# A change to a kernel

A Trainium2 kernel in raw Bass for eight cores. Each change is traced through the code before it is run; then its result is given, and at the end why.

## The inputs

From the reference program:

~~~python
D_MODEL = 1024
BATCH = 16
SEQ = 2048
DEPTH = 1
RET_HEADS = 4
RET_DK = 128
RET_DV = 256
RET_CHUNK = 128
NSA_HEADS = 8
NSA_KV_GROUPS = 2
NSA_GROUP_HEADS = NSA_HEADS // NSA_KV_GROUPS
NSA_DK = 64
CMP_BLOCK = 32
CMP_STRIDE = 16
CMP_HIDDEN = 256
SEL_BLOCK = 64
SEL_TOPK = 8
WINDOW = 512
D_FF = 2816
CONV_W = 3
EPS = 1e-6
NEG = -1e30
FORCE = 1e9
IN_SIZES = (RET_HEADS * RET_DK, RET_HEADS * RET_DK, RET_HEADS * RET_DV, RET_HEADS * RET_DV,
            NSA_HEADS * NSA_DK,
            NSA_KV_GROUPS * NSA_DK, NSA_KV_GROUPS * NSA_DK, NSA_KV_GROUPS * NSA_DK,
            NSA_KV_GROUPS * NSA_DK, NSA_KV_GROUPS * NSA_DK, NSA_KV_GROUPS * NSA_DK,
            3 * NSA_HEADS, D_MODEL, D_MODEL)
N_IN = sum(IN_SIZES)
def setup_inputs(seed: int = 0) -> dict:
    key = jax.random.key(seed)
    ks = jax.random.split(key, 24)
    f32 = jnp.float32
    def nrm(k, shape, fan_in):
        return jax.random.normal(k, shape, f32) * (fan_in ** -0.5)
    def gain(k, shape):
        return 1.0 + 0.01 * jax.random.normal(k, shape, f32)
    L = DEPTH
    return {
        "x": jax.random.normal(ks[0], (BATCH, SEQ, D_MODEL), f32),
        "norm_mix": gain(ks[1], (L, D_MODEL)),
        "w_in": nrm(ks[2], (L, D_MODEL, N_IN), D_MODEL),
        "ret_gn_g": gain(ks[3], (L, RET_HEADS * RET_DV)),
        "cmp_pos_k": 0.02 * jax.random.normal(ks[4], (L, CMP_BLOCK, NSA_DK), f32),
        "cmp_w1_k": nrm(ks[5], (L, CMP_BLOCK * NSA_DK, CMP_HIDDEN), CMP_BLOCK * NSA_DK),
        "cmp_b1_k": 0.01 * jax.random.normal(ks[6], (L, CMP_HIDDEN), f32),
        "cmp_w2_k": nrm(ks[7], (L, CMP_HIDDEN, NSA_DK), CMP_HIDDEN),
        "cmp_pos_v": 0.02 * jax.random.normal(ks[8], (L, CMP_BLOCK, NSA_DK), f32),
        "cmp_w1_v": nrm(ks[9], (L, CMP_BLOCK * NSA_DK, CMP_HIDDEN), CMP_BLOCK * NSA_DK),
        "cmp_b1_v": 0.01 * jax.random.normal(ks[10], (L, CMP_HIDDEN), f32),
        "cmp_w2_v": nrm(ks[11], (L, CMP_HIDDEN, NSA_DK), CMP_HIDDEN),
        "w_ret_o": nrm(ks[12], (L, RET_HEADS * RET_DV, D_MODEL), RET_HEADS * RET_DV),
        "w_nsa_o": nrm(ks[13], (L, NSA_HEADS * NSA_DK, D_MODEL), NSA_HEADS * NSA_DK),
        "w_out": nrm(ks[14], (L, D_MODEL, D_MODEL), D_MODEL),
        "norm_ffn": gain(ks[15], (L, D_MODEL)),
        "w_up": nrm(ks[16], (L, D_MODEL, 2 * D_FF), D_MODEL),
        "conv_w": nrm(ks[17], (L, CONV_W, D_FF), CONV_W),
        "conv_b": 0.01 * jax.random.normal(ks[18], (L, D_FF), f32),
        "w_down": nrm(ks[19], (L, D_FF, D_MODEL), D_FF),
        "norm_final": gain(ks[20], (D_MODEL,)),
    }
~~~

## The kernel

This version passes the check below. Parts that the changes do not touch are left out, as marked.

~~~python
import contextlib
import numpy as np
import ml_dtypes
import concourse.bass as bass
import concourse.mybir as mybir
from concourse.bass_utils import run_bass_kernel_spmd
F32 = mybir.dt.float32
BF16 = mybir.dt.bfloat16
ALU = mybir.AluOpType
AF = mybir.ActivationFunctionType
AXX = mybir.AxisListType.X
S_LEN = 2048
D = 1024
DFF = 2816
NFC = DFF // 128
# ... lines 16 to 19 left out
TT = 256
NSEQ = 2
NTOK = NSEQ * S_LEN
NTL = NTOK // TT
TPS = S_LEN // TT
class Lane:
    def __init__(self, eng, own=None):
# ... lines 27 to 30 left out
    def wait_ge(self, sem, value):
        if value > self.seen.get(sem.name, 0):
            self.seen[sem.name] = value
            self.e.wait_ge(sem, value)
# ... lines 35 to 38 left out
def ordinals(order, *kinds):
    out = {}
    for lab in order:
        if lab[0] in kinds:
            out[lab] = len(out) + 1
    return out
def running(order, kinds, of):
    out = [0]
    for lab in order:
        if lab[0] in kinds:
            out.append(out[-1] + of.get(lab[0], 0))
    return out
def make_consts():
    c = {}
    bf = ml_dtypes.bfloat16
# ... lines 54 to 74 left out
    c["c_qaug"] = qaug.reshape(2 * 4, 4 * S_LEN).astype(bf)
    kaug = np.stack([t // 128, t % 128, np.ones(S_LEN), np.ones(S_LEN)]).astype(np.float64)
    c["c_kaug"] = kaug.astype(bf)
    pc = 16 * np.arange(127) + 31
    caug = np.stack([pc // 128, pc % 128, np.ones(127), np.ones(127)]).astype(np.float64)
    c["c_caug"] = caug.astype(bf)
# ... lines 81 to 87 stand in the diff
    cur = tt // 64
    jj = np.arange(32)
    force = (jj[None, None, :] == 0) | (jj[None, None, :] == cur[:, :, None]) | (jj[None, None, :] == cur[:, :, None] - 1)
    fut = jj[None, None, :] > cur[:, :, None]
    Bm = 1e9 * force - 1e9 * fut
    c["c_impB"] = np.ascontiguousarray(Bm.transpose(1, 0, 2).reshape(128, 16 * 32)).astype(bf)
    cs = 16 * np.arange(127)
    js = 64 * np.arange(32)
    ovl = ((cs[:, None] < js[None, :] + 64) & (cs[:, None] + 32 > js[None, :])).astype(f)
    c["c_ovl"] = np.concatenate([np.full((127, 1), 2.0, f), ovl], axis=1).astype(bf)
    return c
class Prog:
# ... lines 100 to 103 left out
    def din(self, name, shape, dt=F32):
        self.in_names.append(name)
        return self.nc.dram_tensor(name, list(shape), dt, kind="ExternalInput").ap()
    def sb(self, name, shape, dt):
        self.uid += 1
        return self.st.enter_context(self.nc.sbuf_tensor(f"s{self.uid}_{name}", list(shape), dt))
    def sem(self, name):
        return self.sst.enter_context(self.nc.semaphore(name))
    def build(self):
# ... lines 113 to 131 left out
        self.cd = {}
# ... lines 133 to 139 left out
        self.hT_scr = nc.dram_tensor("hT_scr", [128, 8, NTOK], BF16, kind="Internal").ap()
        self.wup_scr = nc.dram_tensor("wup_scr", [NFC, 128, 2048], BF16, kind="Internal").ap()
# ... lines 142 to 146 left out
        self.wgb_scr = nc.dram_tensor("wgb_scr", [128, 8192], BF16, kind="Internal").ap()
        self.wout_scr = nc.dram_tensor("wout_scr", [128, 8192], BF16, kind="Internal").ap()
        self.vs_scr = nc.dram_tensor("vs_scr", [128, NTOK // 128, 130], BF16, kind="Internal").ap()
        self.vw_scr = nc.dram_tensor("vw_scr", [128, NTOK // 128, 130], BF16, kind="Internal").ap()
        with contextlib.ExitStack() as st, contextlib.ExitStack() as sst:
            self.st, self.sst = st, sst
            self.banks = [st.enter_context(nc.psum_tensor(f"psf{i}", [128, 512], F32)) for i in range(7)]
# ... lines 154 to 167 left out
            self.s_wf = [self.sem(f"wf{j}") for j in range(22)]
# ... lines 169 to 192 left out
        self.xn = [self.sb(f"xn{i}", [128, D], BF16) for i in range(n)]
# ... lines 194 to 218 left out
    def pass_a(self):
        nc = self.nc
        ident, psb, banks = self.ident, self.psb, self.banks
        xt, xn, ss, junk, mhalf = self.xt, self.xn, self.ss, self.junk, self.mhalf
        lg = np.log1p(-np.exp2(-5.0 - np.arange(4, dtype=np.float64)))
        decay = [float(np.exp(lg[h] * 128)) for h in range(4)]
        gen = banks[0:3]
# ... lines 226 to 235 left out
        hTs = [self.sb(f"hTA{b}", [128, 8, TT], BF16) for b in range(2)]
# ... lines 237 to 247 left out
        maT = self.sb("maT", [128, 8, TT], BF16)
# ... lines 249 to 251 left out
        on = self.sb("on4", [128, D], F32)
# ... lines 253 to 260 left out
        def project(t):
            out = [("tr", t, 0), ("tr", t, 1)]
            out += [("q", t, 0), ("k", t, 0), ("q", t, 1), ("k", t, 1)]
            out += [("v", t, 0, 0), ("v", t, 0, 1), ("zt", t, 0), ("g", t, 0, 0), ("g", t, 0, 1)]
            out += [("v", t, 1, 0), ("v", t, 1, 1), ("zt", t, 1), ("g", t, 1, 0), ("g", t, 1, 1)]
            return out
        order = [("sq", k // 2, k % 2) for k in range(4)]
        halves = [project(t) for t in range(2)]
        for t in range(2):
            order += [("xn", t, 0), ("xn", t, 1)] + halves[t][0:6]
        for half in halves:
            order += half[6:9] + half[11:14]
        for half in halves:
            order += half[9:11] + half[14:16]
        for t in range(NTL):
            fill = []
# ... lines 277 to 288 stand in the diff
            core = []
            for c in range(2):
                core += [("inner", t, c), ("mix", t, c), ("kv", t, c, 0), ("kv", t, c, 1), ("norm", t, c)]
            n = 0
            for i, lab in enumerate(core):
                order.append(lab)
                upto = ((i + 1) * len(fill) + len(core) - 1) // len(core)
                order += fill[n:upto]
                n = max(n, upto)
        t = NTL - 1
# ... lines 299 to 316 left out
        s_gen, s_ga, s_gd = self.sem("r_gen"), self.sem("r_ga"), self.sem("r_gd")
# ... lines 318 to 323 left out
        s_st, s_h, s_kv = self.sem("r_st"), [self.sem(f"r_h{i}") for i in range(2)], [self.sem(f"r_kv{i}") for i in range(2)]
        def pe_body(eng):
            pe = Lane(eng)
            def gen_bank(lab):
                i = gi[lab]
                if i > 3:
                    pe.wait_ge(s_ga, gen_act[i - 3])
                    pe.wait_ge(s_gd, gen_dve[i - 3])
# ... lines 332 to 338 left out
            for lab in order:
# ... lines 340 to 376 left out
                elif kind in ("ga", "ya"):
                    cc = lab[2]
# ... lines 379 to 473 left out
        def act_body(eng):
            act = Lane(eng, s_act)
            for lab in order:
# ... lines 477 to 510 left out
                elif kind == "ga":
                    cc = lab[2]
# ... lines 513 to 556 left out
        def dve_body(eng):
# ... lines 558 to 565 left out
            for lab in order:
# ... lines 567 to 649 left out
                elif kind == "ya":
                    cc = lab[2]
# ... lines 652 to 708 left out
        def sp_body(eng):
            sp = Lane(eng)
# ... lines 711 to 775 left out
    def b_order(self):
# ... lines 777 to 780 left out
        order, fin, free = [], {}, {"SP": 0.0, "PE": 0.0, "ACT": 0.0, "DVE": 0.0, "POOL": 0.0}
        waiting = []
# ... lines 783 to 799 left out
        def ready_at(item):
            lab, us, follow, group, others = item
# ... lines 802 to 808 left out
        def take(item):
            lab, us, follow, group, others = item
# ... lines 811 to 819 left out
        def run(main, begin, end):
# ... lines 821 to 823 left out
            while any(s for k in kinds for s in k):
# ... lines 825 to 836 left out
                else:
                    nxt = [max([0.0] + [fin[f] for f in w[3]]) for w in waiting if all(f in fin for f in w[3])]
# ... lines 839 to 846 left out
        def pairs_of(n):
            out = []
            for p in self.pairs[n]:
# ... lines 850 to 855 left out
                prev = [("X",) + self.plist[m - 3]] if m >= 3 else []
# ... lines 857 to 889 left out
        def group(name, pieces, us, follow, engine, ev, ev_us, more=()):
            out = []
            for i in range(pieces):
                lab = name + (i,)
                last = i == pieces - 1
                others = [(ev, engine, ev_us, [lab])] + list(more) if last else []
                out.append((lab, us, follow if i == 0 else [], (name, ev), others))
            return out
        def prologue(n):
            q = []
            for rr in range(2):
                ev = self.qev(n, rr)
                q += group(("q", n, rr), 2, 0.87, [], "ACT" if ev[0] == "qea" else "DVE", ev, 1.3)
            out = [q]
            for sub in range(2):
                k = (n, sub)
                old = (n, 0) if sub else (n - 1, 1)
                two = (n - 1, sub)
                s = []
                for g in range(2):
                    ring = [("c_po",) + two + (0,)] if n else []
                    s += group(("c_score",) + k + (g,), 1, 0.22, [self.qev(n, 0), self.qev(n, 1)] + ring, "ACT", ("c_exp",) + k + (g,), 0.6,
                               [(("c_mask",) + k, "DVE", 0.75, [("c_exp",) + k + (0,), ("c_exp",) + k + (1,)])] if g else [])
                s += group(("c_pi",) + k, 1, 0.3, [("c_mask",) + k], "DVE", ("c_imp",) + k, 1.0)
                s += group(("c_po",) + k, 1, 0.3, [("c_mask",) + k], "DVE", ("c_o",) + k, 1.0,
                           [(("c_top",) + k, "DVE", 2.0, [("c_imp",) + k, ("c_o",) + k])])
# ... lines 916 to 936 stand in the diff
        run([], prologue(0), [])
        for n in range(NTL):
            waiting.append((("ldm", n), "SP", 0.0, [("wo", n - 1, 1, 1, 1)] if n >= 1 else []))
            for sub in range(2):
                waiting.append((("ldx", n, sub), "SP", 0.0, [("woev", n - 1, sub, 0), ("woev", n - 1, sub, 1)] if n >= 1 else []))
            if n >= 1 and n + 1 < NTL:
# ... lines 943 to 951 stand in the diff
        return order
    def pass_b(self):
# ... lines 954 to 956 left out
        scb, gen, acc = self.banks[0:3], self.banks[3:6], [self.banks[6], self.bank7]
# ... lines 958 to 961 left out
        KST = [[self.KV0[:, g * S_LEN:(g + 1) * S_LEN] for g in range(2)], [self.sb(f"KST1{g}", [128, S_LEN], BF16) for g in range(2)]]
        KWT = [[self.KV0[:, (2 + g) * S_LEN:(3 + g) * S_LEN] for g in range(2)], [self.sb(f"KWT1{g}", [128, S_LEN], BF16) for g in range(2)]]
        VS1 = [self.sb(f"VS1{s}", [128, 16, 2, 65], BF16) for s in range(NSEQ)]
        VW1 = [self.sb(f"VW1{s}", [128, 16, 2, 65], BF16) for s in range(NSEQ)]
        wgb = self.sb("wgb", [128, 8, D], BF16)
        wout = self.sb("wout", [128, 8, D], BF16)
        w2 = self.w2s
        xt = [self.sb(f"xt{i}", [128, D], F32) for i in range(2)]
        cmask = self.sb("cmask", [128, 2048], BF16)
# ... lines 971 to 973 left out
        hTs = [self.sb(f"hTB_{b}", [128, 8, TT], BF16) for b in range(3)]
        QTs = [[self.sb(f"QT{b}{g}", [128, 4, TT], BF16) for g in range(2)] for b in range(2)]
        maT = self.sb("maTN", [128, 8, TT], BF16)
        nso = self.sb("nso", [128, 2, 512], BF16)
        noT = self.sb("noT", [128, 4, TT], BF16)
        SELB = [self.sb(f"SELB{i}", [128, 96], BF16) for i in range(2)]
# ... lines 980 to 982 left out
        rdc = [self.sb(f"rdc{i}", [128, 16], F32) for i in range(2)]
        rdd = [self.sb(f"rdd{i}", [128, 4], F32) for i in range(4)]
# ... lines 985 to 992 stand in the diff
            out = []
            for sub in range(2):
# ... lines 995 to 1000 left out
            self.pairs.append(out)
        order = self.b_order()
        pi = ordinals(order, "A")
        xi = ordinals(order, "X")
# ... lines 1005 to 1007 left out
        mi = ordinals(order, "B")
        GEN = {"q": 2, "gb": 2, "wo": 2, "no": 1, "otr": 1, "c_score": 1, "c_pi": 1, "c_po": 1, "c_selT": 1}
        gs, ge = {}, {}
        for lab in order:
            if lab[0] in GEN:
                if lab[-1] == 0:
                    gs[lab[:-1]] = len(gs) + 1
                if lab[-1] == GEN[lab[0]] - 1:
                    ge[lab[:-1]] = len(ge) + 1
        g_list = list(gs)
        reader = {"c_score": "c_exp", "c_pi": "c_imp", "c_po": "c_o", "c_selT": "c_sel", "gb": "gbev", "no": "noev", "wo": "woev", "otr": "otrev"}
        ga = ordinals(order, "c_exp", "qea", "gbev")
# ... lines 1020 to 1037 stand in the diff
        s_cm, s_ct = self.sem("a_cm"), self.sem("a_ct")
        s_sc, s_exp, s_mask, s_pv = self.sem("a_sc"), self.sem("a_exp"), self.sem("a_mask"), self.sem("a_pv")
        s_fin, s_add, s_nso, s_mer = self.sem("a_fin"), self.sem("a_add"), self.sem("a_nso"), self.sem("a_mer")
        s_o = [self.sem(f"a_o{i}") for i in range(2)]
        def pe_body(eng):
            pe = Lane(eng)
            def gen_bank(g):
                i = gs[g]
                if i > 3:
                    was = g_list[i - 4]
                    ev = self.qev(*was[1:]) if was[0] == "q" else (reader[was[0]],) + was[1:]
                    if ev in ga:
                        pe.wait_ge(s_ga, ga[ev])
                    else:
                        pe.wait_ge(s_gd, gd[ev])
                return gen[(i - 1) % 3]
            def q_ready(n):
                pe.wait_ge(s_qa[n % 2], 64 * (n // 2 + 1))
                for rr in range(2):
                    ev = self.qev(n, rr)
                    if ev in ga:
# ... lines 1059 to 1065 stand in the diff
                g_id = lab[:-1]
                if kind == "q":
                    rr, dr = lab[2], lab[3]
                    bank = gen_bank(g_id)
                    pe.wait_ge(self.s_wn, 32)
                    pe.wait_ge(s_h[n % 3], 32 * (n // 3 + 1))
                    for kc in range(8):
                        ins = eng.matmul(bank[:, dr * TT:(dr + 1) * TT], lhsT=wnq[:, kc, 2 * rr + dr, :, :].rearrange("p g d -> p (g d)"), rhs=hTs[n % 3][:, kc, :],
                                         start=(kc == 0), stop=(kc == 7))
                    if dr == 1:
                        ins.then_inc(s_gen, 1)
# ... lines 1077 to 1083 stand in the diff
                        ins.then_inc(s_gen, 1)
                elif kind == "c_score":
                    sub, g = lab[2], lab[3]
# ... lines 1087 to 1090 left out
                    eng.matmul(bank[0:nb, :].rearrange("p (r t) -> p r t", r=4), lhsT=KCM[s][g][0:KD[g], 0:nb],
                               rhs=QTs[b][g][0:KD[g], :, sub * 128:(sub + 1) * 128], start=True, stop=True).then_inc(s_gen, 1)
# ... lines 1093 to 1105 left out
                elif kind == "c_selT":
# ... lines 1107 to 1109 left out
                    eng.matmul(bank[0:96, 0:128], lhsT=SELB[sub][:, :], rhs=ident[:, :], start=True, stop=True).then_inc(s_gen, 1)
                elif kind == "A":
# ... lines 1112 to 1118 left out
                    pe.wait_ge(s_gd, gd[("c_sel", n, sub)])
                    pe.wait_ge(s_exp, p - 3)
                    eng.matmul(scb[(p - 1) % 3][:, :].rearrange("p (r t) -> p r t", r=4), lhsT=KT[0:KD[g], j * 128:(j + 1) * 128],
                               rhs=QTs[b][g][0:KD[g], :, sub * 128:(sub + 1) * 128], start=True, stop=True).then_inc(s_sc, 1)
# ... lines 1123 to 1145 left out
                elif kind == "no":
                    cc = lab[2]
                    bank = gen_bank(g_id)
                    pe.wait_ge(s_gd, gd[("otrev", n, 0)])
                    pe.wait_ge(s_gd, gd[("otrev", n, 1)])
                    for dc in range(2):
                        for k4 in range(4):
                            ins = eng.matmul(bank[:, dc * TT:(dc + 1) * TT], lhsT=wno[:, k4, (cc + dc) * 128:(cc + dc + 1) * 128], rhs=noT[:, k4, :], start=(k4 == 0), stop=(k4 == 3))
                    ins.then_inc(s_gen, 1)
# ... lines 1155 to 1161 stand in the diff
                    if piece == 1:
                        ins.then_inc(s_gen, 1)
        def act_body(eng):
            act = Lane(eng, s_act)
            for lab in order:
                kind, n = lab[0], lab[1]
                if kind == "c_exp":
# ... lines 1169 to 1171 left out
                    act.wait_ge(s_gen, ge[src])
                    if n >= 1:
                        act.wait_ge(s_gen, ge[("c_pi", n - 1, sub)])
                        act.wait_ge(s_gen, ge[("c_po", n - 1, sub)])
                    eng.activation(out=cpe[sub][0:nb, g, :], in_=gen[(gs[src] - 1) % 3][0:nb, :], func=AF.Exp, scale=0.125).then_inc(s_ga, 1)
                elif kind == "qea":
                    rr = lab[2]
                    src = ("q", n, rr)
                    bank = gen[(gs[src] - 1) % 3]
                    act.wait_ge(s_gen, ge[src])
                    if n >= 2:
                        act.wait_ge(s_sc, last_pair[n - 2])
                    for g in range(2):
# ... lines 1185 to 1194 stand in the diff
                    if p > 7:
                        act.wait_ge(s_pv, vi[("C",) + self.plist[p - 8]])
                    eng.activation(out=pe_[(p - 1) % 7][:], in_=scb[(p - 1) % 3][:, :], func=AF.Exp, scale=0.125).then_inc(s_exp, 1)
        def dve_body(eng):
# ... lines 1199 to 1208 stand in the diff
            for lab in order:
                kind, n = lab[0], lab[1]
                b = n % 2
                if kind == "qev":
                    rr = lab[2]
                    src = ("q", n, rr)
                    bank = gen[(gs[src] - 1) % 3]
                    dve.wait_ge(s_gen, ge[src])
                    if n >= 2:
                        dve.wait_ge(s_sc, last_pair[n - 2])
                    for g in range(2):
                        ins = eng.tensor_copy(out=QTs[b][g][QROW[g], 2 * rr:2 * rr + 2, :], in_=bank[QROW[g], :].rearrange("p (a n) -> p a n", a=2))
                    ins.then_inc(s_gd, 1)
                elif kind == "c_mask":
# ... lines 1223 to 1226 left out
                    dve.wait_ge(s_c, 64)
                    for g in range(2):
                        dve.wait_ge(s_ga, ga[("c_exp", n, sub, g)])
                    eng.tensor_tensor(out=pe3, in0=pe3, in1=cmask[0:nb, i * 128:(i + 1) * 128].unsqueeze(1).to_broadcast([nb, 8, 128]), op=ALU.mult).then_inc(s_cm, 1)
                elif kind == "c_imp":
# ... lines 1232 to 1234 left out
                    dve.wait_ge(s_gen, ge[src])
                    if n >= 1:
                        dve.wait_ge(s_gd, gd[("c_o", n - 1, sub)])
# ... lines 1238 to 1240 left out
                    eng.tensor_tensor(out=it8[sub][:], in0=bank3[:, :, 1:33], in1=rdc[sub][:, 0:8].unsqueeze(2).to_broadcast([128, 8, 32]), op=ALU.mult).then_inc(s_gd, 1)
                elif kind == "c_o":
# ... lines 1243 to 1246 left out
                    dve.wait_ge(s_gen, ge[src])
                    if n >= 2:
                        dve.wait_ge(s_nso, nsi[("nso", n - 2, sub)])
                    eng.tensor_tensor(out=ONSs[b][sub][:], in0=bank3, in1=rdc[sub][:, 8:16].unsqueeze(2).to_broadcast([128, 8, 64]), op=ALU.mult).then_inc(s_gd, 1)
                elif kind == "c_top":
# ... lines 1252 to 1254 left out
                    dve.wait_ge(s_gd, gd[("c_imp", n, sub)])
                    if n >= 1:
                        dve.wait_ge(s_gen, ge[("c_selT", n - 1, sub)])
# ... lines 1258 to 1265 left out
                elif kind == "c_sel":
                    sub = lab[2]
                    src = ("c_selT",) + lab[1:]
                    dve.wait_ge(s_gen, ge[src])
                    for g in range(2):
                        ins = eng.tensor_copy(out=QTs[b][g][SROW[g], :, sub * 128:(sub + 1) * 128], in_=gen[(gs[src] - 1) % 3][SROW[g], 0:128].unsqueeze(1).to_broadcast([32, 4, 128]))
                    ins.then_inc(s_gd, 1)
# ... lines 1273 to 1293 left out
                elif kind == "otrev":
                    sub = lab[2]
                    src = ("otr", n, sub)
                    dve.wait_ge(s_gen, ge[src])
                    if n >= 1:
                        dve.wait_ge(s_gen, ge[("no", n - 1, 6)])
# ... lines 1300 to 1310 stand in the diff
                    src = ("wo", n, sub, half)
                    k = 2 * n + sub
                    xs = xt[k % 2][:, half * 512:(half + 1) * 512]
                    dve.wait_ge(s_gen, ge[src])
                    dve.wait_ge(s_x[k % 2], 16 * (k // 2 + 1))
                    eng.tensor_tensor(out=xs, in0=xs, in1=gen[(gs[src] - 1) % 3][:, :], op=ALU.add).then_inc(s_gd, 1)
        def pool_body(eng):
            pool = Lane(eng, s_pool)
            pool.settle(eng.memset(KWT[0][0][64:96, :], 0.0))
            pool.settle(eng.memset(KST[0][1][32:64, :], 0.0))
            eng.memset(KWT[0][1][0:64, :], 0.0).then_inc(s_kz[0], 1)
            for lab in order:
                kind, n = lab[0], lab[1]
                b = n % 2
                if kind == "S":
# ... lines 1326 to 1329 left out
                    pool.wait_ge(s_gd, gd[("c_o", n, sub)])
                    pool.wait_ge(s_add, si[lab] - 1)
                    eng.tensor_tensor(out=dst, in0=dst, in1=ft[(d - 1) % 2][:], op=ALU.add).then_inc(s_add, 1)
                elif kind == "nso":
                    sub = lab[2]
                    pool.wait_ge(s_add, si[("S", n, sub, 1, 1)])
                    if n >= 1:
                        pool.wait_ge(s_gen, ge[("otr", n - 1, sub)])
# ... lines 1338 to 1347 stand in the diff
                src = self.k_scr.rearrange("p k n -> k p n")[d, g * 64:(g + 1) * 64, :]
                eng.dma_start(out=KT[s][g][QROW[g], :], in_=src[:, s * S_LEN:(s + 1) * S_LEN]).then_inc(s_ks[s], 16)
                if KT is KST:
                    eng.dma_start(out=KT[s][g][SROW[g], :], in_=self.cd["c_ehot"]).then_inc(s_ks[s], 16)
            def load_values(s, V, scr):
                eng.dma_start(out=V[s][:].rearrange("p k g d -> p k (g d)"), in_=scr[:, s * 16:(s + 1) * 16, :]).then_inc(s_ks[s], 16)
            def halves(dst, scr, n, sem):
                for sub in range(2):
                    c0 = self.at(n, sub)[2] * 128
                    eng.dma_start(out=dst[:, :, sub * 128:(sub + 1) * 128], in_=scr[:, :, c0:c0 + 128]).then_inc(sem, 16)
            def positions(n):
                for sub in range(2):
                    c0 = self.at(n, sub)[1] * 128
# ... lines 1361 to 1388 stand in the diff
                    r0 = self.at(n, sub)[2] * 128
                    sp.wait_ge(s_o[sub], 16 * n)
                    eng.dma_start(out=xt[sub][:], in_=self.x[r0:r0 + 128, :]).then_inc(s_x[sub], 16)
                elif kind == "ldm":
                    if n >= 1:
                        sp.wait_ge(s_gen, ge[("wo", n - 1, 1, 1)])
                    halves(maT, self.mav, n, s_m)
                elif kind == "ldh" and n >= 2:
                    if n >= 3:
# ... lines 1398 to 1406 stand in the diff
                    r0 = self.at(n, sub)[2] * 128
                    if gd[lab] == max(gd[("woev", n, sub, h)] for h in range(2)):
                        sp.wait_ge(s_gd, gd[lab])
                        eng.dma_start(out=self.x1_scr[r0:r0 + 128, :], in_=xt[sub][:]).then_inc(s_o[sub], 16)
            for k in range(2):
                sp.wait_ge(s_o[k], 16 * NTL)
# ... lines 1413 to 1418 left out
    def pass_f(self):
        nc = self.nc
        ident, psb, banks = self.ident, self.psb, self.banks
        xt, xn, ss, junk = self.xt, self.xn, self.ss, self.junk
        mhalf = self.mhalf
        wupB = self.sb("wupB", [128, 6, 2048], BF16)
        wups = self.wups + [wupB[:, i, :] for i in range(6)]
# ... lines 1426 to 1432 left out
        hTs = [self.sb(f"hTF{b}", [128, 8, TT], BF16) for b in range(2)]
# ... lines 1434 to 1438 left out
        order = [("sq", 0, 0), ("sq", 0, 1), ("xn", 0, 0), ("tr", 0, 0), ("xn", 0, 1), ("tr", 0, 1)]
# ... lines 1440 to 1465 left out
        for lab in order:
# ... lines 1467 to 1472 left out
        for lab in order:
# ... lines 1474 to 1484 left out
        s_c, s_g = self.sem("f_c"), self.sem("f_g")
# ... lines 1486 to 1528 left out
        def act_body(eng):
            act = Lane(eng, s_act)
            for lab in order:
                kind, t = lab[0], lab[1]
                if kind == "sq":
# ... lines 1534 to 1536 left out
                    eng.activation(out=junk[:], in_=xt[k % 4][:], func=AF.Square, scale=1.0 / 32, accum_out=ss[k % 4][:]).then_inc(s_sq, 1)
                elif kind == "tr":
                    sub = lab[2]
                    act.wait_ge(s_tr, ti[lab])
                    if t >= 2:
                        act.wait_ge(s_b, ui[("up", t - 2, NFC - 1)])
                    eng.copy(out=hTs[t % 2][:, :, sub * 128:(sub + 1) * 128], in_=psb[:].rearrange("p (k j) -> p k j", k=8)).then_inc(s_psb, 1)
                elif kind == "conv":
                    fc = lab[2]
                    pa = banks[bank_of[("a", t, fc)] % 7]
                    act.wait_ge(s_c, 48)
# ... lines 1548 to 1556 left out
                    eng.activation(out=t1r[(xi[lab] - 1) % 3][:], in_=pa[:, 2:2 + TT], func=AF.Copy, scale=cw[:, fc * 3 + 2:fc * 3 + 3]).then_inc(s_t1, 1)
# ... lines 1558 to 1564 left out
                elif kind == "fsq":
# ... lines 1566 to 1569 left out
                    eng.activation(out=junk[:], in_=xt[k % 4][:], func=AF.Square, scale=1.0 / 32, accum_out=fss[k % 2][:]).then_inc(s_sq, 1)
# ... lines 1571 to 1579 left out
        def dve_body(eng):
            dve = Lane(eng, s_dve)
            for lab in order:
                kind, t = lab[0], lab[1]
                if kind == "xn":
                    k = 2 * t + lab[2]
                    dve.wait_ge(s_g, 16)
                    dve.wait_ge(s_rs, pi[("sq", t, lab[2])])
                    if k >= 3:
                        dve.wait_ge(s_tr, ti[("tr", (k - 3) // 2, (k - 3) % 2)])
                    eng.scalar_tensor_tensor(out=xn[k % 3][:], in0=xt[k % 4][:], scalar=ss[k % 4][:, 0:1], in1=gff[:], op0=ALU.mult, op1=ALU.mult).then_inc(s_xn, 1)
                elif kind == "conv":
# ... lines 1592 to 1594 left out
                    dve.wait_ge(s_c, 48)
                    dve.wait_ge(s_t1, xi[lab])
                    dve.settle(eng.scalar_tensor_tensor(out=t1[:], in0=pa[:, 1:1 + TT], scalar=cw[:, fc * 3 + 1:fc * 3 + 2], in1=t1[:], op0=ALU.mult, op1=ALU.add))
                    eng.scalar_tensor_tensor(out=t1[:], in0=pa[:, 0:TT], scalar=cw[:, fc * 3:fc * 3 + 1], in1=t1[:], op0=ALU.mult, op1=ALU.add).then_inc(s_rd, 1)
                elif kind == "glu":
# ... lines 1600 to 1604 left out
                    eng.tensor_tensor(out=uT[:, fc, :], in0=ger[(m - 1) % 2][:], in1=banks[bank_of[("b", t, fc)] % 7][:, 0:TT], op=ALU.mult).then_inc(s_rd, 1)
                elif kind == "down":
# ... lines 1607 to 1609 left out
                    eng.tensor_tensor(out=xs, in0=xs, in1=banks[bank_of[lab] % 7][:, :], op=ALU.add).then_inc(s_rd, 1)
                elif kind == "fin":
                    k = 2 * t + lab[2]
                    dve.wait_ge(s_rs, pi[("fsq", t, lab[2])])
                    dve.wait_ge(s_o[k % 2], 16 * (k // 2))
# ... lines 1615 to 1626 stand in the diff
                f1 = min(NFC, 4 * i + 4)
# ... lines 1628 to 1634 stand in the diff
                elif kind == "fin":
                    k = 2 * t + lab[2]
                    sp.wait_ge(s_ob, k + 1)
                    eng.dma_start(out=self.out[k * 128:(k + 1) * 128, :], in_=osb[k % 2][:]).then_inc(s_o[k % 2], 16)
            for i in range(2):
                sp.wait_ge(s_o[i], 16 * NTL)
# ... lines 1641 to 1692 left out
~~~

## The check

Each version is built for the chip and then run in the instruction-level simulator with its race detector on. The run must end, and the outputs must be finite and agree with the reference within bounds. A version can fail by a data race, a semaphore race, a deadlock, NaN or inf, wrong values, a read of memory that it has not written, or a refusal by the build. The simulator fills memory that was never written with NaN and refuses most reads of bytes that still belong to an earlier tile. The race detector takes semaphore waits and drains, with what follows from them, as order. Queue order serves between TensorE's matmuls and transposes, except in the row-tile case below; on another engine it does not order a compute instruction's write after an earlier compute instruction's read, whatever the distance. It also counts as data races, when nothing orders them, two engines on one PSUM bank and 32-partition quadrant, reads included; two matmuls from different row tiles of one tiling mode into one bank and quadrant; and two Pool instructions in which different Q7 cores both read or both write the same 16 partitions, the cores being counted from each operand's start partition. A wait on an engine's compute instruction covers its earlier compute instructions. Most reads of SBUF or PSUM bytes last written under another tensor's name are refused, padding included.

## Change 1, to the kernel above

~~~diff
--- before.py
+++ after.py
@@ -81,7 +81,8 @@
     c["c_ehot"] = (-30000.0 * (np.arange(32)[:, None] == (t[None, :] // 64))).astype(f).astype(bf)
     tt = (128 * np.arange(16)[:, None] + np.arange(128)[None, :])
     cm = (pc[:, None, None] <= tt[None, :, :]).astype(f)
-    c["c_cmask"] = np.ascontiguousarray(cm.reshape(127, 16 * 128)).astype(bf)
+    c["c_cmask"] = np.zeros((128, 16 * 128), bf)
+    c["c_cmask"][0:127] = cm.reshape(127, 16 * 128).astype(bf)
     kb = np.arange(128)
     c["c_caus"] = (kb[:, None] <= kb[None, :]).astype(f).astype(bf)
     c["c_far"] = (kb[:, None] > kb[None, :]).astype(f).astype(bf)
@@ -277,12 +278,12 @@
             if 1 <= t < NTL - 1:
                 fill += [("sq", t + 1, 0), ("sq", t + 1, 1)]
             fill += [("key", t, 0), ("val", t, 0), ("val", t, 1)]
+            new = project(t + 1) if 1 <= t < NTL - 1 else []
+            if new:
+                fill += [("xn", t + 1, 0), ("xn", t + 1, 1)]
             if t >= 1:
                 fill += [("rot", t - 1, 1)]
             fill += [("key", t, 1)]
-            new = project(t + 1) if 1 <= t < NTL - 1 else []
-            if new:
-                fill += [("xn", t + 1, 0), ("xn", t + 1, 1)]
             ya = [("ya", t - 1, cc) for cc in range(4)] if t >= 1 else []
             fill += ya[0:1] + new[0:1] + ya[1:3] + new[1:2] + ya[3:4] + [("ga", t, 0)] + new[2:] + [("ga", t, 1)]
             fill += [("rot", t, 0), ("ga", t, 2), ("ga", t, 3)]
@@ -916,21 +917,23 @@
                 s += group(("c_selT",) + k, 1, 0.06, [("c_top",) + k], "DVE", ("c_sel",) + k, 1.4)
                 out.append(s)
             return out
+        def gates(n):
+            gb = []
+            for cc in range(0, 8, 2):
+                prev = [("merge", n - 1, cc)] if n else []
+                gb += group(("gb", n, cc), 2, 0.87, prev, "ACT", ("gbev", n, cc), 0.6)
+            return gb
         def epilogue(n):
             e = []
             for sub in range(2):
                 e += group(("otr", n, sub), 1, 0.22, [("nso", n, sub)], "DVE", ("otrev", n, sub), 0.69)
-            gb = []
-            for cc in range(0, 8, 2):
-                prev = [("noev", n, cc - 4)] if cc >= 4 else []
-                gb += group(("gb", n, cc), 2, 0.87, prev, "ACT", ("gbev", n, cc), 0.6)
             for cc in range(0, 8, 2):
                 e += group(("no", n, cc), 1, 0.87, [("otrev", n, 0), ("otrev", n, 1), ("gbev", n, cc)], "DVE", ("noev", n, cc), 0.69,
                            [(("merge", n, cc), "POOL", 1.17, [("noev", n, cc)])])
             for sub in range(2):
                 for half in range(2):
                     e += group(("wo", n, sub, half), 2, 0.86, [("merge", n, 6)], "DVE", ("woev", n, sub, half), 0.69)
-            return [gb, e]
+            return [e]
         self.plist, self.dlist, pending = [], [], []
         self.left, self.first, self.last = {}, {}, {}
         order += [("ldh", 0), ("ldq", 0), ("ldh", 1), ("ldq", 1)]
@@ -943,9 +946,12 @@
                 waiting.append((("ldq", n + 1), "SP", 0.0, [("A",) + p for p in self.pairs[n - 1]]))
             if n + 2 < NTL:
                 waiting.append((("ldh", n + 2), "SP", 0.0, [("gb", n - 1, 6, 1), ("q", n - 1, 1, 1)] if n >= 1 else []))
-            begin, end = prologue(n + 1) if n + 1 < NTL else [], epilogue(n - 1) if n else []
+            begin, end = prologue(n + 1) if n + 1 < NTL else [], [gates(n)] + (epilogue(n - 1) if n else [])
             if 4 <= n < 8:
                 waiting.append((("ldw", n), "SP", 0.0, []))
+            if n == NTL - 1:
+                waiting.append((("ldn", n), "SP", 0.0, [("q", n, 1, 1)]))
+                waiting.append((("ldk", n), "SP", 0.0, [("A",) + p for p in self.pairs[n]]))
             run(pairs_of(n), begin, end)
         run([], [], epilogue(NTL - 1))
         settle_others(1e9)
@@ -985,8 +991,7 @@
         imps = [self.sb(f"imp{i}", [128, 2, 40], F32) for i in range(2)]
         it8 = [self.sb(f"it8_{i}", [128, 8, 32], F32) for i in range(2)]
         ft = [self.sb(f"ft{i}", [128, 4, 64], F32) for i in range(2)]
-        sgb = [self.sb(f"sgb{i}", [128, 2 * TT], F32) for i in range(2)]
-        tmb = [self.sb(f"tmb{i}", [128, 2 * TT], F32) for i in range(2)]
+        sgb = [self.sb(f"sgb{i}", [128, 2 * TT], F32) for i in range(4)]
         qaug = self.cd["c_qaug"].rearrange("a (r t) -> a r t", r=4)
         self.pairs = []
         for n in range(NTL):
@@ -1020,18 +1025,15 @@
         gd = ordinals(order, "qev", "c_imp", "c_o", "c_sel", "noev", "woev", "otrev")
         cmi = ordinals(order, "c_mask")
         cti = ordinals(order, "c_top")
-        noi = ordinals(order, "noev")
         mgi = ordinals(order, "merge")
         nsi = ordinals(order, "nso")
-        gbi = ordinals(order, "gbev")
-        at_noi = {v: k for k, v in noi.items()}
         last_pair = {n: max(pi[("A",) + p] for p in self.pairs[n]) for n in range(NTL)}
         s_act, s_dve = self.sem("a_act"), self.sem("a_dve")
         s_c, s_zero, s_pool = self.sem("a_c"), self.sem("a_zero"), self.sem("a_pool")
         s_kz = [self.sem(f"a_kz{i}") for i in range(NSEQ)]
         s_h = [self.sem(f"a_h{i}") for i in range(3)]
         s_x = [self.sem(f"a_x{i}") for i in range(2)]
-        s_m, s_wb = self.sem("a_m"), self.sem("a_wb")
+        s_m, s_wgb, s_wout = self.sem("a_m"), self.sem("a_wgb"), self.sem("a_wout")
         s_ks = [self.sem(f"a_ks{i}") for i in range(NSEQ)]
         s_qa = [self.sem(f"a_qa{i}") for i in range(2)]
         s_gen, s_ga, s_gd = self.sem("a_gen"), self.sem("a_ga"), self.sem("a_gd")
@@ -1059,7 +1061,6 @@
                         pe.wait_ge(s_ga, ga[ev])
                     else:
                         pe.wait_ge(s_gd, gd[ev])
-            pe.wait_ge(s_zero, 1)
             for lab in order:
                 kind, n = lab[0], lab[1]
                 b = n % 2
@@ -1077,7 +1078,7 @@
                 elif kind == "gb":
                     cc, dc = lab[2], lab[3]
                     bank = gen_bank(g_id)
-                    pe.wait_ge(s_wb, 16)
+                    pe.wait_ge(s_wgb, 16)
                     for kc in range(8):
                         ins = eng.matmul(bank[:, dc * TT:(dc + 1) * TT], lhsT=wgb[:, kc, (cc + dc) * 128:(cc + dc + 1) * 128], rhs=hTs[n % 3][:, kc, :], start=(kc == 0), stop=(kc == 7))
                     if dc == 1:
@@ -1155,7 +1156,7 @@
                 elif kind == "wo":
                     sub, half, piece = lab[2], lab[3], lab[4]
                     bank = gen_bank(g_id)
-                    pe.wait_ge(s_wb, 32)
+                    pe.wait_ge(s_wout, 16)
                     pe.wait_ge(s_mer, mgi[("merge", n, 6)])
                     for cc in range(4 * piece, 4 * piece + 4):
                         ins = eng.matmul(bank[:, :], lhsT=maT[:, cc, sub * 128:(sub + 1) * 128], rhs=wout[:, cc, half * 512:(half + 1) * 512], start=(cc == 0), stop=(cc == 7))
@@ -1185,10 +1186,11 @@
                         ins = eng.copy(out=QTs[n % 2][g][QROW[g], 2 * rr:2 * rr + 2, :], in_=bank[QROW[g], :].rearrange("p (a n) -> p a n", a=2))
                     ins.then_inc(s_ga, 1)
                 elif kind == "gbev":
-                    src, m = ("gb",) + lab[1:], gbi[lab]
+                    src = ("gb",) + lab[1:]
                     act.wait_ge(s_gen, ge[src])
-                    act.wait_ge(s_gd, gd[at_noi[m - 2]] if m > 2 else 0)
-                    eng.activation(out=sgb[(m - 1) % 2][:], in_=gen[(gs[src] - 1) % 3][:, :], func=AF.Tanh, scale=0.5).then_inc(s_ga, 1)
+                    if n >= 1:
+                        act.wait_ge(s_mer, mgi[("merge", n - 1, lab[2])])
+                    eng.activation(out=sgb[lab[2] // 2][:], in_=gen[(gs[src] - 1) % 3][:, :], func=AF.Tanh, scale=0.5).then_inc(s_ga, 1)
                 elif kind == "X":
                     p = xi[lab]
                     act.wait_ge(s_sc, p)
@@ -1199,10 +1201,10 @@
             dve = Lane(eng, s_dve)
             for bb in range(2):
                 for g in range(2):
-                    eng.memset(QTs[bb][g][(64, 0)[g]:(96, 64)[g], :, :], 0.0)
+                    ins = eng.memset(QTs[bb][g][(64, 0)[g]:(96, 64)[g], :, :], 0.0)
+                ins.then_inc(s_zero, 1)
             for k in range(2):
-                ins = eng.memset(SELB[k][:], 0.0)
-            ins.then_inc(s_zero, 1)
+                eng.memset(SELB[k][:], 0.0)
             eng.memset(KWT[1][0][64:96, :], 0.0)
             eng.memset(KST[1][1][32:64, :], 0.0)
             eng.memset(KWT[1][1][0:64, :], 0.0).then_inc(s_kz[1], 1)
@@ -1300,11 +1302,10 @@
                     eng.tensor_copy(out=noT[:, :, sub * 128:(sub + 1) * 128], in_=gen[(gs[src] - 1) % 3][:, :].rearrange("p (k j) -> p k j", k=4)).then_inc(s_gd, 1)
                 elif kind == "noev":
                     cc = lab[2]
-                    src, m = ("no", n, cc), noi[lab]
+                    src = ("no", n, cc)
                     dve.wait_ge(s_gen, ge[src])
                     dve.wait_ge(s_ga, ga[("gbev", n, cc)])
-                    dve.wait_ge(s_mer, m - 2)
-                    eng.scalar_tensor_tensor(out=tmb[(m - 1) % 2][:], in0=sgb[(gbi[("gbev", n, cc)] - 1) % 2][:], scalar=1.0, in1=gen[(gs[src] - 1) % 3][:, :],
+                    eng.scalar_tensor_tensor(out=sgb[cc // 2][:], in0=sgb[cc // 2][:], scalar=1.0, in1=gen[(gs[src] - 1) % 3][:, :],
                                              op0=ALU.add, op1=ALU.mult).then_inc(s_gd, 1)
                 elif kind == "woev":
                     sub, half = lab[2], lab[3]
@@ -1338,10 +1339,9 @@
                     eng.tensor_copy(out=nso[:, sub, :], in_=ONSs[b][sub][:].rearrange("p h d -> p (h d)")).then_inc(s_nso, 1)
                 elif kind == "merge":
                     cc = lab[2]
-                    m = noi[("noev", n, cc)]
                     pool.wait_ge(s_gd, gd[("noev", n, cc)])
                     pool.wait_ge(s_m, 32 * (n + 1))
-                    eng.tensor_tensor(out=maT[:, cc:cc + 2, :], in0=tmb[(m - 1) % 2][:].rearrange("p (a n) -> p a n", a=2), in1=maT[:, cc:cc + 2, :], op=ALU.add).then_inc(s_mer, 1)
+                    eng.tensor_tensor(out=maT[:, cc:cc + 2, :], in0=sgb[cc // 2][:].rearrange("p (a n) -> p a n", a=2), in1=maT[:, cc:cc + 2, :], op=ALU.add).then_inc(s_mer, 1)
         def sp_body(eng):
             sp = Lane(eng)
             def load_keys(s, g, KT, d):
@@ -1361,28 +1361,45 @@
                     for g in range(2):
                         eng.dma_start(out=QTs[n % 2][g][AROW[g], :, sub * 128:(sub + 1) * 128], in_=qaug[g * 4:(g + 1) * 4, :, c0:c0 + 128]).then_inc(s_qa[n % 2], 16)
             halves(hTs[0], self.hT_scr, 0, s_h[0])
-            eng.dma_start(out=cmask[0:127, :], in_=self.cd["c_cmask"]).then_inc(s_c, 16)
+            load_keys(1, 0, KWT, 3)
+            load_keys(1, 1, KWT, 3)
+            load_values(1, VW1, self.vw_scr)
             sp.wait_ge(s_zero, 1)
             positions(0)
+            eng.dma_start(out=cmask[:], in_=self.cd["c_cmask"]).then_inc(s_c, 16)
             for dst, src in ((impB, "c_impB"), (caus, "c_caus"), (far, "c_far")):
                 eng.dma_start(out=dst[:], in_=self.cd[src]).then_inc(s_c, 16)
+            halves(hTs[1], self.hT_scr, 1, s_h[1])
+            sp.wait_ge(s_zero, 2)
+            positions(1)
+            load_keys(1, 0, KST, 2)
+            load_keys(1, 1, KST, 2)
+            load_values(1, VS1, self.vs_scr)
             for s in (1, 0):
-                for g in range(2):
-                    load_keys(s, g, KWT, 3)
-                    load_keys(s, g, KST, 2)
-                load_values(s, VW1, self.vw_scr)
-                load_values(s, VS1, self.vs_scr)
+                if s == 0:
+                    eng.dma_start(out=wgb[:].rearrange("p k n -> p (k n)"), in_=self.wgb_scr).then_inc(s_wgb, 16)
+                    for g in range(2):
+                        load_keys(s, g, KWT, 3)
+                        load_keys(s, g, KST, 2)
+                    load_values(s, VW1, self.vw_scr)
+                    load_values(s, VS1, self.vs_scr)
                 sp.wait_ge(s_kz[s], 1)
                 for g in range(2):
                     for KT in (KWT, KST):
                         eng.dma_start(out=KT[s][g][AROW[g], :], in_=self.cd["c_kaug"]).then_inc(s_ks[s], 16)
-            halves(hTs[1], self.hT_scr, 1, s_h[1])
-            eng.dma_start(out=wgb[:].rearrange("p k n -> p (k n)"), in_=self.wgb_scr).then_inc(s_wb, 16)
-            eng.dma_start(out=wout[:].rearrange("p k n -> p (k n)"), in_=self.wout_scr).then_inc(s_wb, 16)
+            eng.dma_start(out=wout[:].rearrange("p k n -> p (k n)"), in_=self.wout_scr).then_inc(s_wout, 16)
             for lab in order:
                 kind, n = lab[0], lab[1]
                 if kind == "ldw":
                     for f in (2 * n - 8, 2 * n - 7):
+                        eng.dma_start(out=self.wups[f], in_=self.wup_scr[f]).then_inc(self.s_wf[f], 16)
+                elif kind == "ldn":
+                    sp.wait_ge(s_gen, ge[("q", n, 1)])
+                    for f in (12, 13):
+                        eng.dma_start(out=self.wups[f], in_=self.wup_scr[f]).then_inc(self.s_wf[f], 16)
+                elif kind == "ldk":
+                    sp.wait_ge(s_sc, last_pair[n])
+                    for f in range(8, 12):
                         eng.dma_start(out=self.wups[f], in_=self.wup_scr[f]).then_inc(self.s_wf[f], 16)
                 elif kind == "ldx":
                     sub = lab[2]
@@ -1398,9 +1415,8 @@
                         sp.wait_ge(s_gen, ge[("gb", n - 3, 6)])
                         sp.wait_ge(s_gen, ge[("q", n - 3, 1)])
                     halves(hTs[n % 3], self.hT_scr, n, s_h[n % 3])
-                elif kind == "ldq" and n >= 1:
-                    if n >= 2:
-                        sp.wait_ge(s_sc, last_pair[n - 2])
+                elif kind == "ldq" and n >= 2:
+                    sp.wait_ge(s_sc, last_pair[n - 2])
                     positions(n)
                 elif kind == "woev":
                     sub = lab[2]
@@ -1615,12 +1631,12 @@
                     eng.scalar_tensor_tensor(out=osb[k % 2][:], in0=xt[k % 4][:], scalar=fss[k % 2][:, 0:1], in1=gfin[:], op0=ALU.mult, op1=ALU.mult).then_inc(s_ob, 1)
         def sp_body(eng):
             sp = Lane(eng)
-            for k in range(2):
+            for k in range(4):
                 eng.dma_start(out=xt[k][:], in_=self.x1_scr[k * 128:(k + 1) * 128, :]).then_inc(s_x[k], 16)
             eng.dma_start(out=gff[:], in_=self.g_ffn_row).then_inc(s_g, 16)
             for dst, src in ((cw, self.convw), (cb, self.convb), (gfin, self.g_fin)):
                 eng.dma_start(out=dst[:], in_=src).then_inc(s_c, 16)
-            for fc in range(8, NFC):
+            for fc in range(14, NFC):
                 eng.dma_start(out=wups[fc], in_=self.wup_scr[fc]).then_inc(self.s_wf[fc], 16)
             wd = self.wdn_scr.rearrange("(f p) n -> p f n", p=128)
             for i in range(6):
@@ -1628,7 +1644,7 @@
                 eng.dma_start(out=wdn[:, 4 * i:f1, :], in_=wd[:, 4 * i:f1, :]).then_inc(s_wd[i], 16)
             for lab in order:
                 kind, t = lab[0], lab[1]
-                if kind == "sq" and t >= 1:
+                if kind == "sq" and t >= 2:
                     k = 2 * t + lab[2]
                     sp.wait_ge(s_ob, k - 3)
                     eng.dma_start(out=xt[k % 4][:], in_=self.x1_scr[k * 128:(k + 1) * 128, :]).then_inc(s_x[k % 4], 16)
~~~

### Trace

**Step 1. The hunks, in order.**
1. `c_cmask` becomes [128, 2048] with a zero row 127.
2. Pass A: `xn(t+1)` moves ahead of `rot(t-1,1)` and `key(t,1)`.
3. `gates(n)` is split out of `epilogue(n)`; each `gb` now follows `merge(n-1,cc)`.
4. `run` for n gets `[gates(n)] + epilogue(n-1)`; labels `ldn` and `ldk` appear at n = 15.
5. `sgb` goes from 2 to 4 buffers; `tmb` is dropped.
6. `noi`, `gbi`, `at_noi` go; `s_wb` splits into `s_wgb` and `s_wout`.
7. PE loses `pe.wait_ge(s_zero, 1)`; its weight waits use the new names.
8. `gbev`, `noev` and `merge` use `sgb[cc // 2]`, `noev` in place.
9. `s_zero` now counts 2, one per QT buffer.
10. SP prologue is reordered; `ldn`/`ldk` load `wups` 8 to 13; `ldq` starts at n = 2.
11. Pass F: four `xt` preloads, `wups` from 14, reloads from t = 2.

**Step 2. cmask.** Could the DMA mismatch in shape? `cmask` is `[128, 2048]` and the constant is now (128, 2048). The DRAM declaration is left out. The reader takes `cmask[0:nb, ...]` after `s_c` 64. The increments are cmask plus three, 4 x 16 = 64. The count is met only when all four have landed.

**Step 3. Pass A order.** Can `xn(t+1)` come before what it needs? `sq(t+1,0)` and `sq(t+1,1)` are the first fill entries printed, and they still stand before it. `tr(t+1)` is `new[0:1]` and `new[1:2]`, still after it. `new` is defined before its new use. For t = 1, fill carries sq(2), key/val, xn(2), rot(0,1), key(1,1), and so on. At t = 15 `new` is empty. The xn buffer waits of pass A are left out; the label indices themselves do not change, and the sequence of xn and tr among themselves does not either.

**Step 4. Schedule of gates.** At n = 0 `end` is `[gates(0)]` with no predecessor. At n = 7 `gb(7,cc)` follows `merge(6,cc)`, which `epilogue(6)` produces in a separate stream of the same run. At n = 15 it follows `merge(14,cc)`; then `epilogue(15)` runs alone. Does the graph have a cycle? `no(n-1,cc)` needs `gbev(n-1,cc)`, made in the previous run; `merge(n-1,cc)` needs `noev(n-1,cc)`; only then comes `gb(n,cc)`. No arrow returns from gates(n) to epilogue(n-1), so the streams cannot block each other on these edges. The scheduler's bank-group limit is left out.

On the engines, `gbev(n,cc)` waits for `mgi[("merge", n - 1, cc)]`, an event whose predecessors come earlier in `order`. A later generic bank that waits for that `gbev` therefore waits only for earlier work.

**Step 5. hTs lifetime.** `gb(n)` reads `hTs[n % 3]`, without an `s_h` wait of its own. `q(n)` on PE waited for `32 * (n // 3 + 1)` earlier, since prologue(n) ran in the previous call. Reload n waits for `ge[("gb", n - 3, 6)]` and `ge[("q", n - 3, 1)]`. For n = 3 that is gb(0), issued in run 0, while the ldh(3) label appears at run 1. Reading earlier than before only shortens the lifetime.

**Step 6. sgb.** Slots are cc // 2 = 0, 1, 2, 3. ACT writes slot 0 at n = 0 freely. DVE `noev(0,0)` waits for `ga[gbev(0,0)]`, reads and rewrites slot 0 in place. Pool `merge(0,0)` waits for `gd[noev(0,0)]`. At n = 1 ACT waits for merge(0,0) through `s_mer`, which implies noev(0,0) finished. Is the dropped `dve.wait_ge(s_mer, m - 2)` missed? The overwrite by `noev(n)` follows `gbev(n)`, which followed `merge(n-1)`; the chain replaces it. Operands: one SBUF input, one PSUM input, fp32 SBUF output; the Trainium skill's PSUM page allows one PSUM tensor input. Pool touches only SBUF. Four buffers of 2 KiB replace two plus two, so space is level.

**Step 7. The removed PE wait.** Who zeroes what PE reads? QTs rows 64:96 (g = 0) and 0:64 (g = 1) are set by DVE memsets. SP takes `s_zero` 1 before `positions(0)` and 2 before `positions(1)`; each increment is on the g = 1 memset, covering the g = 0 one before it. PE's `q_ready` waits for `s_qa`, 64 = four DMAs, which are issued behind those waits. So buffer 0 and buffer 1 are both covered. `SELB` memsets no longer signal directly; `c_top` on DVE follows them after waiting for `gd[c_imp]`, a later DVE event, and `c_selT` comes after it. The `c_selT` wait line is left out, but `s_ct` and the ordering through c_top exist for that purpose.

**Step 8. SP prologue.** Keys for s = 1 are now written before `s_kz[1]`. Do these DMAs overlap the DVE memsets? `QROW` rows must be disjoint from KWT memset rows 64:96 (g = 0) and 0:64 (g = 1), as q output halves 0:64 and 64:128 are; the KST memset 32:64 leaves the one-hot rows. The c_selT output has 96 rows and the one-hot is 32 tall, consistent with 64:96 and 0:32. The old order also loaded these before `s_kz`. Only `c_kaug`, which lands on memset rows, follows the wait, and it still does.

Counts per s: KWT 2, KST 4, values 2, kaug 4, so 12 x 16 = 192 before and after, for s = 1 and s = 0 alike. The PE thresholds are left out. SP waits only for DVE and Pool start-up memsets, so wgb and wout always arrive. Each has its own semaphore reaching 16.

**Step 9. ldq and positions.** ldq(1) formerly called `positions(1)` with no wait; it is now in the prologue, once. `s_qa[1]` reaches 64 for n = 1, 128 at n = 3. ldq(2) still waits for `last_pair[0]`.

**Step 10. Early wups.** Do loads 8 to 13 overwrite live data? The list layout is left out. Sizes fit: KV0 holds four pieces of 2048, and `wnq` has 8 x 4 x 128 = 4096 columns, two pieces. `ldk` waits for `s_sc` at `last_pair[15]`, the last score matmul, so reads of KST[0] and KWT[0] are over; B and C work uses values and exponentials. `ldn` waits for `ge[("q", 15, 1)]`, the final reader of wnq. Pieces: ldw gives 0 to 7, ldk 8 to 11, ldn 12 and 13, pass F 14 to 21; each `s_wf` gets one 16.

Can SP block at ldk ahead of something PE needs? Its dependencies are all A labels of n = 15, so it stands after them; what those need was placed earlier.

**Step 11. Pass F.** k = 2, 3 were loaded at t = 1 behind `s_ob` >= -1 and 0, that is, no wait. They now load at the start onto `s_x[2]` and `s_x[3]`. At t = 2, k = 4 waits for `s_ob` 1 as before. Counts stay.

**Step 12. Weighing.** No printed line gives a race, cycle or stale read. The riskiest new access is the ldk DMA into wups 8 to 11, closed by `sp.wait_ge(s_sc, last_pair[n])` provided those pieces are KV0; next is in-place `sgb`, closed by the `s_mer` wait in `gbev`. The forecast is a pass, with the hidden layout and scheduler as the remaining doubt.

Verdict before the run: it passes the check (chance of passing: 83 in 100).

### Result

The version passed the check. It also gave the right result on a Trainium2 chip.

## Why change 1 passed

A near version failed with a semaphore race:

~~~text
SemaphoreRace: PE (I-10867) waits for semaphore $187 a_wb >= 16, which can be met by SP (I-25620) (incremented it to 16) and also by SP (I-25621) (incremented it to 32): on hardware the wait may pass after either.
~~~

From that version to this one:

~~~diff
--- before.py
+++ after.py
@@ -1034,5 +1034,5 @@
         s_h = [self.sem(f"a_h{i}") for i in range(3)]
         s_x = [self.sem(f"a_x{i}") for i in range(2)]
-        s_m, s_wb = self.sem("a_m"), self.sem("a_wb")
+        s_m, s_wgb, s_wout = self.sem("a_m"), self.sem("a_wgb"), self.sem("a_wout")
         s_ks = [self.sem(f"a_ks{i}") for i in range(NSEQ)]
         s_qa = [self.sem(f"a_qa{i}") for i in range(2)]
@@ -1079,5 +1079,5 @@
                     cc, dc = lab[2], lab[3]
                     bank = gen_bank(g_id)
-                    pe.wait_ge(s_wb, 16)
+                    pe.wait_ge(s_wgb, 16)
                     for kc in range(8):
                         ins = eng.matmul(bank[:, dc * TT:(dc + 1) * TT], lhsT=wgb[:, kc, (cc + dc) * 128:(cc + dc + 1) * 128], rhs=hTs[n % 3][:, kc, :], start=(kc == 0), stop=(kc == 7))
@@ -1157,5 +1157,5 @@
                     sub, half, piece = lab[2], lab[3], lab[4]
                     bank = gen_bank(g_id)
-                    pe.wait_ge(s_wb, 32)
+                    pe.wait_ge(s_wout, 16)
                     pe.wait_ge(s_mer, mgi[("merge", n, 6)])
                     for cc in range(4 * piece, 4 * piece + 4):
@@ -1378,4 +1378,5 @@
             for s in (1, 0):
                 if s == 0:
+                    eng.dma_start(out=wgb[:].rearrange("p k n -> p (k n)"), in_=self.wgb_scr).then_inc(s_wgb, 16)
                     for g in range(2):
                         load_keys(s, g, KWT, 3)
@@ -1387,6 +1388,5 @@
                     for KT in (KWT, KST):
                         eng.dma_start(out=KT[s][g][AROW[g], :], in_=self.cd["c_kaug"]).then_inc(s_ks[s], 16)
-            eng.dma_start(out=wgb[:].rearrange("p k n -> p (k n)"), in_=self.wgb_scr).then_inc(s_wb, 16)
-            eng.dma_start(out=wout[:].rearrange("p k n -> p (k n)"), in_=self.wout_scr).then_inc(s_wb, 16)
+            eng.dma_start(out=wout[:].rearrange("p k n -> p (k n)"), in_=self.wout_scr).then_inc(s_wout, 16)
             for lab in order:
                 kind, n = lab[0], lab[1]
~~~

The version could most easily have broken at the weight loads for the gate and output matmuls. `gb` now runs one tile earlier, and its `wgb` load moves ahead of the s = 0 keys, while `wout` still loads last.

In the near version both DMAs added 16 to `s_wb`, and `gb` waited for `pe.wait_ge(s_wb, 16)`. The message gives the result: PE's wait on `a_wb >= 16` can be met by either of two SP increments, so on hardware it may pass when `wout`, not `wgb`, has landed. The printed "to 16" and "to 32" are only one run's order. The Trainium skill's DMA page holds the reason: two DMAs in flight on one semaphore can fill each other's count, and SP issue order does not order completion.

The line that keeps this version right is `self.sem("a_wgb"), self.sem("a_wout")`, with `pe.wait_ge(s_wgb, 16)` and `pe.wait_ge(s_wout, 16)`. Each semaphore has one DMA and one increment of 16, so each wait has a single cause. Moving the `wgb` load earlier in issue order would not by itself have removed the ambiguity.

The earlier kernel carries the same two-DMA `s_wb` and passed. Why the detector did not report it there is shown by no printed line or message; its gates ran later.

The trace in hindsight. The forecast was right. Step 8 decided it, in one sentence: wgb and wout "Each has its own semaphore reaching 16"; it did not say why sharing would race. Step 12 ranked the `ldk` load and in-place `sgb` as riskiest, and the semaphore split was not among them.

Step 8's "The old order also loaded these before `s_kz`" is true, and its count holds: 12 x 16 = 192 per sequence, unchanged. Step 8 is false in one clause, that `c_kaug` "lands on memset rows": no printed memset touches `KST[s][0]`, which also receives `c_kaug`. That does no harm, since the wait for `s_kz[s]` stands before all four `c_kaug` loads of a sequence. Step 2's 64, step 7's 64 and step 11's `s_ob` values recount correctly.

Steps 2, 7, 8 and 10 leaned on left-out lines: the DRAM shape, the `c_selT` wait, PE thresholds and the `wups` layout. The pass settles these doubts for the simulator, and the chip's right result agrees.

To carry over. When a change moves a matmul or its weight load earlier, check for each partial count on a DMA semaphore whether another DMA in flight adds to it; two loads need two semaphores unless something orders them or each wait takes the count of both.
